# A change to a kernel

A Trainium2 kernel in raw Bass. Each change is traced through the code before it is run; then its result is given, and at the end why.

## The inputs

From the reference program:

~~~python
D_MODEL = 1024
BATCH = 1
SEQ = 512
DEPTH = 1
N_META = 16
CHUNK = 64
META_PAD = (-N_META) % CHUNK
DN_HEADS = 8
DN_DK = 128
DN_DV = 128
DN_QK = DN_HEADS * DN_DK
DN_VW = DN_HEADS * DN_DV
DN_CONV = 5
SC_WIDTH = 1024
SC_CONV = 3
D_FF = -(-8 * D_MODEL // (3 * 256)) * 256
RMS_EPS = 1e-6
L2_EPS = 1e-6
SPLIT_SIZES = [DN_QK, DN_QK, DN_VW, DN_VW, 2 * DN_HEADS, 2 * DN_HEADS,
               SC_WIDTH, SC_WIDTH, SC_WIDTH, D_MODEL, D_MODEL]
W_IN_COLS = sum(SPLIT_SIZES)
SPLIT_POINTS = list(np.cumsum(SPLIT_SIZES)[:-1].tolist())
DEPTH_2 = 2
EPS_RMS = 1e-6
EPS_LN = 1e-5
W_CONV = D_MODEL
CONV_K = 31
W_POOL = D_MODEL
POOL_WINDOWS = (2, 4, 8, 16)
POOL_GROUPS = len(POOL_WINDOWS)
POOL_GW = W_POOL // POOL_GROUPS
W_EVEN_IN = 3 * W_CONV + 2 * W_POOL
W_EVEN_MIX = W_CONV + W_POOL
LRU_HEADS = 12
LRU_HD = 128
W_LRU = LRU_HEADS * LRU_HD
LRU_CONV_K = 4
LRU_C = 8.0
N_EVEN = (DEPTH_2 + 1) // 2
N_ODD = DEPTH_2 // 2
_drawn_inputs = setup_inputs
def setup_inputs(seed=0):
    out = dict(first_inputs(seed))
    for name, value in second_inputs(seed + 1).items():
        if name != "x":
            out[name + "_2"] = value
    return out
def setup_inputs(seed=0):
    import zlib
    import numpy as np
    out = dict(_drawn_inputs(seed))
    spreads = {}
    factors = {'dn_norm_w': 7.421,
     'norm2_w': 3.879,
     'norm_even_2': 4.611,
     'conv_a_b_2': 8.0,
     'ln_a_g_2': 8.0,
     'ln_a_b_2': 33.067,
     'pool_b_2': 8.0,
     'norm_odd_2': 6.127,
     'b_rg_2': 64.0,
     'b_ig_2': 47.006,
     'final_norm_2': 7.984,
     'conv_c_b_2': 8.0}
    for name, (base, spread) in spreads.items():
        noise = np.random.default_rng([zlib.crc32(name.encode()), seed]).standard_normal(out[name].shape)
        drawn = base * np.exp(spread * noise) if base else spread * noise
        out[name] = __import__('jax').numpy.asarray(drawn.astype(out[name].dtype))
    for name, factor in factors.items():
        out[name] = (out[name] * factor).astype(out[name].dtype)
    return out
~~~

## The kernel

This version passes the check below. Parts that the changes do not touch are left out, as marked.

~~~python
from contextlib import ExitStack
import numpy as np
import concourse.bass as bass
from concourse import mybir
F32 = mybir.dt.float32
F32R = mybir.dt.float32r
BF16 = mybir.dt.bfloat16
ALU = mybir.AluOpType
ACT = mybir.ActivationFunctionType
P = 128
D = 1024
KT = D // P
SEQ = 512
# ... lines 14 to 16 left out
H = 8
CH = 128
NCH = SEQ // CH
NB = NCH + 1
# ... lines 21 to 46 left out
PARAMS = [("norm1", KT, 1), ("cq", H, 5), ("ck", H, 5), ("cv", H, 5), ("sc", KT, 3), ("dnn", 1, 1),
          ("norm2", KT, 1), ("fin1", KT, 1), ("even", KT, 1), ("ca", KT, 31), ("cab", KT, 1),
          ("lng", KT, 1), ("lnb", KT, 1), ("pb", KT, 1), ("psc", KT, 1), ("odd", KT, 1), ("cc", LT, 4),
          ("ccb", LT, 1), ("brg", LT, 1), ("big", LT, 1), ("lam", LT, 1), ("fin2", KT, 1)]
PAR = {}
NPAR = 0
for _name, _n, _k in PARAMS:
    PAR[_name] = (NPAR, _n, _k)
    NPAR += _n * _k
NPAR_PAD = NPAR + (-NPAR) % 8
CONSTS = ["ident", "ones", "ones128", "mean1024", "mean128", "uf", "vf", "ub", "vb", "nf", "nb"]
# ... lines 58 to 60 left out
SIDE = {1: [("ba", 0)], 2: [("bat", 0)], 3: [("gd", 0)], 4: [("dk", 0)], 5: [("kt", 0)], 6: [("n2", 0)],
        9: [("pg", 0)], 10: [("pk", 0)], 11: [("pg", 1)], 12: [("pk", 1)], 13: [("pg", 2), ("kt", 1)], 14: [("pk", 2), ("n2", 1)],
# ... lines 63 to 66 left out
class Signal:
    def __init__(self, sem, **parts):
        self.sem, self.base, n = sem, {}, 0
        for name, count in parts.items():
            self.base[name] = n
            n += count
    def at(self, part, n):
        return self.sem, self.base[part] + n
class Mark:
    def __init__(self, sem):
        self.sem = sem
    def at(self, n):
        return self.sem, n + 1
def build(nc, a, out):
    ctx = ExitStack()
    with ctx:
        def sem(name):
            return ctx.enter_context(nc.semaphore(name))
        start = nc.sbuf_base + (-nc.sbuf_base) % 32
        top = [start]
        def at(name, shape, offset, dt=F32):
            return nc.alloc_sbuf_tensor_at(name, shape, dt, offset=offset)
# ... lines 89 to 99 left out
        par = put("par", [P, NPAR_PAD])
        cf = put("cf", [P, len(CONSTS), P])
        small = put("small", [P, 128])
# ... lines 103 to 112 left out
        k_tok = z("k_tok", [P, 2, NCH, HG, P], 50688)
        v_tok = z("v_tok", [P, 2, NCH, HG, P], 67072)
# ... lines 115 to 121 left out
        n2 = z("n2", [P, NB, H], tb + 1600)
# ... lines 123 to 129 left out
        W = 103680
# ... lines 131 to 141 left out
        ksq = z("ksq", [P, NCH * HG, P], W2 + 4224)
# ... lines 143 to 159 left out
        zero = z("zero", [P, 344], W + 10560)
# ... lines 161 to 198 left out
        ps = ctx.enter_context(nc.psum_tensor("ps", [P, 8, 512], F32))
        def cmat(name):
            return cf[:, CIDX[name], :]
        def pcol(name, tile, tap=0):
            o, n, k = PAR[name]
            return par[:, o:o + n * k].rearrange("p (n k) -> p n k", k=k)[:, tile, tap:tap + 1]
        def row(i, n=SEQ, off=0):
            return tmp[:, i, off:off + n]
        def pair(v):
            return v.rearrange("p (b n) -> p b n", b=2)
        eps_col = small[:, 124:125]
        eps128_col = small[:, 125:126]
        eps5_col = small[:, 126:127]
        lam2 = small[:, 0:12]
        lamc = small[:, 112:124]
# ... lines 214 to 223 left out
        ss = Signal(sem("s_ss"), n1=1, q=H, z=H, n2=1, n3=2, mu=1, va=1, n4=1, fin=1)
        pg = Signal(sem("s_pg"), ba=1, bat=1, dk=1)
        ev = Signal(sem("s_ev"), z=KT, sc=KT, bsc=KT, bdn=KT, gu=FT, glu=KT, bval=KT,
                    agate=KT, bgate=KT, xr=LT, lru=2 * LT, lgate=LT)
        si = Signal(sem("s_si"), t=3 * H)
        rt = Signal(sem("s_rt"), n1=1, q=H, z=H, n2=1, n3=2, va=1, n4=1, lru=1, fin=1)
        sq = Signal(sem("s_sq"), n1=KT, q=H, z=H, out=KT, down=2 * KT, va=KT, mix=KT, lout=KT)
        hi = Signal(sem("s_rnd"), n1=KT, sc=KT, bdn=KT, n2=KT, gu=FT, n3=KT, bval=KT, bgate=KT, n4=KT,
                    xr=LT, lgate=LT)
        au = Signal(sem("s_au"), u=KT)
        ahi = Signal(sem("s_ahi"), a=KT)
# ... lines 235 to 242 stand in the diff
        ln = Signal(sem("s_ln"), su=KT, mu=1, c=KT, n=KT, a=KT)
        dv = Signal(sem("s_dv"), z=2 * KT, bsc=KT, bdn=2 * KT, out=KT, gu=FT, down=KT, glu=KT, pool=2 * 4, bgate=KT,
                    mix=KT, lru=LT, lgate=6 * LT, lout=KT)
        dp = Signal(sem("s_dp"), p=sum(j // 2 + 4 for j in range(KT)))
        dg = Signal(sem("s_dg"), halo=4, n2=1, zero=1, wlo=1, b=1, ch=20, lam=20)
        zr = Signal(sem("s_zr"), sc=1, bval=4, xr=2)
        lo = Signal(sem("s_rem"), n1=KT, sc=KT, bdn=KT, n2=KT, gu=FT, n3=KT, bval=KT, bgate=KT, n4=KT,
                    xr=LT, lgate=LT)
        zhi, zlo = Signal(sem("s_zhi"), z=KT), Signal(sem("s_zlo"), z=KT)
        alo = Signal(sem("s_alo"), a=KT)
        nr = Signal(sem("s_nr"), q=H)
        pz = Signal(sem("s_pz"), st=1, oT=1)
        m_gr, m_kk, m_qk, m_kt, m_ktm, m_vt, m_vtm = (Mark(sem(f"m_{n}")) for n in ("gr", "kk", "qk", "kt", "ktm", "vt", "vtm"))
        m_arg, m_a, m_p, m_kte, m_vte, m_vme, m_nc, m_sub = (Mark(sem(f"m_{n}")) for n in ("arg", "a", "p", "kte", "vte", "vme", "nc", "sub"))
# ... lines 257 to 295 left out
        def cell(tab, n, c, h0, count, width):
            return tab[0:n, c, h0:h0 + count].unsqueeze(2).to_broadcast([n, count, width])
# ... lines 298 to 308 left out
        def dve_bat(e):
            e.wait_ge(*pg.at("bat", 1))
            e.wait_ge(*hh.at("n1", KT))
# ... lines 312 to 314 left out
            dt = small[:, 16:32].unsqueeze(1).to_broadcast([P, NB, 16])
            e.tensor_copy(beta[:], ba[:, :, 0:16]).then_inc(dg.sem, 1)
            e.tensor_tensor(t0, ba[:, :, 16:32], dt, ALU.add).then_inc(dg.sem, 1)
            e.wait_ge(*dg.at("ch", 1))
            e.tensor_scalar(t[1], t[0], -1.0, None, ALU.mult).then_inc(dg.sem, 1)
            e.wait_ge(*dg.at("ch", 2))
            e.tensor_tensor(t[1], t[1], t[0], ALU.min).then_inc(dg.sem, 1)
        def dve_gd(e):
            t = [tmpc[:, i, :] for i in range(4)]
            t0 = t[0].rearrange("p (c n) -> p c n", c=NB)
            ea = small[:, 32:48].unsqueeze(1).to_broadcast([P, NB, 16])
            e.wait_ge(*ga.at("ex", 1))
            n = log1p(e, dg, "ch", 3, t[1], t[2], t[3])
            e.scalar_tensor_tensor(t[0], t[0], 0.0, t[1], ALU.max, ALU.add).then_inc(dg.sem, 1)
            e.wait_ge(*dg.at("ch", n + 1))
            e.wait_ge(*ga.at("eA", 1))
            e.scalar_tensor_tensor(gdec[:], t0, -1.0, ea, ALU.mult, ALU.mult).then_inc(dg.sem, 1)
            for _ in range(20 - n - 2):
                e.sem_inc(dg.sem, 1)
        def pe_pg(e, x):
            hf, h0, c = pair_of(x)
            for d in range(2):
# ... lines 337 to 342 left out
                for u in range(HG):
                    g = gdec[:, c, d * H + h0 + u:d * H + h0 + u + 1].to_broadcast([P, P])
                    mm = e.matmul(bankv(6 + d, P, P)[:, u], g, cmat("ub" if d else "uf"), start=True, stop=True)
# ... lines 346 to 359 left out
        def dve_pg(e, x):
            hf, h0, c = pair_of(x)
            for d in range(2):
                m = 2 * x + d
                e.wait_ge(*m_gr.at(m))
                if m < 2:
                    e.wait_ge(*lo.at("n1", KT))
                spilled(e, s_pP, m)
                for u in range(HG):
                    v = e.scalar_tensor_tensor(dec[:, d, u], bankv(6 + d, P, P)[:, u], gcol[:, c, d * H + h0 + u:d * H + h0 + u + 1],
                                               cmat("nb" if d else "nf"), ALU.subtract, ALU.add)
                v.then_inc(m_arg.sem, 1)
        def act_pg(e, x):
            for d in range(2):
                m = 2 * x + d
                e.wait_ge(*m_arg.at(m))
                if x == 0:
                    e.wait_ge(*lo.at("n1", KT))
# ... lines 378 to 430 left out
        def sub_part(e, hf, part):
# ... lines 432 to 445 left out
            for j in range(first, last):
# ... lines 447 to 449 left out
                e.tensor_tensor(prd, blk[:, j + 1:, j:j + 1].to_broadcast([P, k, w]), inv[:, j:j + 1, 0:w].to_broadcast([P, k, w]),
# ... lines 451 to 464 left out
        def pe_kt(e, hf):
            for i in range(HG):
# ... lines 467 to 470 left out
                elif hf:
                    e.wait_ge(*rt.at("q", HG))
                for c in range(NCH):
                    mm = e.transpose(ps[:, 4 + i % 2, c * P:(c + 1) * P], kT[:, h, toks(c + 1)], cmat("ident"))
                mm.then_inc(m_kt.sem, 1)
            e.wait_ge(*m_kte.at(HG * hf + 2))
            for i in range(HG):
                mm = e.transpose(ps[0:META, 4, i * P:(i + 1) * P], kT[:, HG * hf + i, 0:META], cmat("ident"))
            mm.then_inc(m_ktm.sem, 1)
        def dve_kt(e, hf):
            for i in range(HG):
                e.wait_ge(*m_kt.at(HG * hf + i))
                e.tensor_copy(k_tok[:, hf, :, i, :], ps[:, 4 + i % 2, :].rearrange("p (c n) -> p c n", c=NCH)).then_inc(m_kte.sem, 1)
        def act_kt(e, hf):
            e.wait_ge(*m_ktm.at(hf))
            e.wait_ge(*hh.at("n1", KT))
# ... lines 487 to 494 left out
        def dve_n2(e, hf):
            h = slice(HG * hf, HG * hf + HG)
            e.wait_ge(*m_ksq.at(2 * hf + 1))
            e.wait_ge(*dg.at("n2", 1))
            e.tensor_reduce(n2[:, 1:NB, h], ksq[:].rearrange("p (c u) m -> p c u m", u=HG), mybir.AxisListType.X, ALU.add).then_inc(m_nc.sem, 1)
            e.tensor_reduce(n2[0:META, 0, h], ksq_m[0:META], mybir.AxisListType.X, ALU.add).then_inc(m_nc.sem, 1)
            e.wait_ge(*m_nc.at(4 * hf + 1))
            e.tensor_scalar(n2[:, :, h], n2[:, :, h], 1e-6, None, ALU.add).then_inc(m_nc.sem, 1)
            e.wait_ge(*m_nc.at(4 * hf + 2))
            e.reciprocal(rn[:, :, h], n2[:, :, h]).then_inc(dg2.sem, 1)
# ... lines 505 to 510 left out
        def act_nk(e, hf):
            h = slice(HG * hf, HG * hf + HG)
            e.wait_ge(*m_nc.at(4 * hf + 2))
            e.activation(nk[:, :, h], n2[:, :, h], ACT.Sqrt).then_inc(m_nk.sem, 1)
        def pe_vt(e, p):
            for i in range(2):
                h = 2 * p + i
                e.wait_ge(*si.at("t", tile_of("v", h) + 1))
                if p == 0:
                    e.wait_ge(*m_mc.at(3))
                    e.wait_ge(*rt.at("q", H))
# ... lines 522 to 525 left out
                for c in range(NCH):
                    mm = e.transpose(ps[:, 4 + i, c * P:(c + 1) * P], vT[:, h, toks(c + 1)], cmat("ident"))
                mm.then_inc(m_vt.sem, 1)
            e.wait_ge(*m_vte.at(2 * p))
            for i in range(2):
                mm = e.transpose(ps[0:META, 4, i * P:(i + 1) * P], vT[:, 2 * p + i, 0:META], cmat("ident"))
            mm.then_inc(m_vtm.sem, 1)
        def dve_vt(e, p):
# ... lines 534 to 541 left out
            for i in range(2):
                h = 2 * p + i
                e.wait_ge(*m_vt.at(h))
                e.tensor_tensor(v_tok[:, h // HG, :, h % HG, :], ps[:, 4 + i, :].rearrange("p (c n) -> p c n", c=NCH),
                                nk[:, 1:NB, h:h + 1].to_broadcast([P, NCH, P]), ALU.mult).then_inc(m_vte.sem, 1)
# ... lines 547 to 549 left out
        def pe_mg(e):
            e.wait_ge(*rt.at("q", H))
            e.wait_ge(*m_kme.at(1))
            for h in range(H):
                g = gdec[0:META, 0, h:h + 1].to_broadcast([META, META])
                e.matmul(ps[0:META, 4, h * META:(h + 1) * META], g, cmat("uf")[0:META, 0:META], start=True, stop=True)
# ... lines 556 to 560 left out
        def dve_mg(e):
# ... lines 562 to 564 left out
            e.tensor_tensor(m_dec[0:META], m_dec[0:META], cmat("nf")[0:META, 0:META].unsqueeze(1).to_broadcast([META, H, META]), ALU.add).then_inc(m_mc.sem, 1)
# ... lines 566 to 578 left out
        def dve_msub(e):
# ... lines 580 to 585 left out
            for j in range(META - 1):
# ... lines 587 to 589 left out
                e.tensor_tensor(prd, blk[:, j + 1:, j:j + 1].to_broadcast([H, k, w]), inv[:, j:j + 1, 0:w].to_broadcast([H, k, w]), ALU.mult).then_inc(m_ms.sem, 1)
# ... lines 591 to 631 left out
        def blocks(t, odd):
            return t[:].rearrange("p u (n two b) -> p u two n b", two=2, b=BLK)[:, :, odd]
# ... lines 634 to 818 left out
        def act_on_sq(e, h):
            if h >= 2:
                e.wait_ge(*ss.at("z", h - 1))
# ... lines 822 to 826 left out
        def pe_on(e, h):
            e.wait_ge(*sq.at("z", h + 1))
            if h >= 2:
                e.wait_ge(*rt.at("z", h - 1))
            else:
                e.wait_ge(*ev.at("z", KT))
            e.matmul(ps[:, 6 + h % 2, :], cmat("mean128"), on_sq[h // HG][:, h % 2, :], start=True, stop=True).then_inc(ss.sem, 1)
        def act_on_rt(e, h):
            e.wait_ge(*ss.at("z", h + 1))
            if h >= 2:
                e.wait_ge(*dv.at("z", 2 * (h - 2) + 1))
            e.activation(on_r[h // HG][:, h % 2, :], ps[:, 6 + h % 2, :], ACT.Sqrt, bias=eps_col).then_inc(rt.sem, 1)
        def dve_on(e, h):
            r = on_r[h // HG][:, h % 2, :]
            e.wait_ge(*rt.at("z", h + 1))
            e.reciprocal(r, r).then_inc(rc.sem, 1)
            e.wait_ge(*rc.at("z", h + 1))
            e.scalar_tensor_tensor(oT[:, h, :], oT[:, h, :], pcol("dnn", 0), r, ALU.mult, ALU.mult).then_inc(dv.sem, 1)
# ... lines 845 to 862 left out
        def conv_step(e, k, t):
# ... lines 864 to 866 left out
            w = pcol("ca", k, TAPS - 1 - t)
            if t == 0:
                return e.tensor_scalar(acc, u_in[:, k, :], w, pcol("cab", k), ALU.mult, ALU.add)
# ... lines 870 to 878 left out
        def log1p(e, sig, part, n, y, t1, t2):
# ... lines 880 to 882 left out
            e.reciprocal(t2, t1).then_inc(sig.sem, 1)
# ... lines 884 to 902 left out
        def sp_program(e):
# ... lines 904 to 911 left out
            for n in range(len(TILES) + 1):
                if n < len(TILES):
                    load_unit(e, n + RAW)
                if n == 3:
                    e.wait_ge(*dg.at("zero", 1))
                    for t in (d_x, d_y):
                        e.dma_start(bass.AP(tensor=t, offset=0, ap=[[8256, P], [344, 24], [1, 344]]), zero[:].unsqueeze(1).to_broadcast([P, 24, 344])).then_inc(s_zf, 16)
# ... lines 919 to 943 left out
                    load_unit(e, BASE["z"] + RAW + 2 * (q - 4))
                    load_unit(e, BASE["z"] + RAW + 2 * (q - 4) + 1)
            for u in range(BASE["z"] + RAW + KT, NU):
                load_unit(e, u)
            for k in range(0, KT, 2):
# ... lines 949 to 954 stand in the diff
            e.wait_ge(s_cst, 64)
            e.wait_ge(*ad.at("n1", KT - 1))
            for b, (t0, t1) in enumerate(BOTH):
                mm = e.matmul(ps[:, 4 + b, 0:HALF], cmat("mean1024"), cacc[:, 0, t0:t1], start=True, stop=True)
            mm.then_inc(ss.sem, 1)
            for n in range(len(TILES) + 1):
                if n < len(TILES):
                    if n == 0:
                        e.wait_ge(*dg.at("halo", 4))
                    if n >= 2:
                        e.wait_ge(*cv.at("t", 4 * (n - 1)))
                    gemm(e, n, [ps[:, 2 * (n % 2) + v, 0:HALF + 4] for v in range(2)], TAP5, hp_hi, hp_lo, K8,
                         ready=(lambda k: lo.at("n1", k + 1)) if n == 0 else None).then_inc(s_pe, 1)
                i = query(n - 2)
                if i is not None:
                    e.wait_ge(*sq.at("q", i + 1))
                    if i >= 1:
                        e.wait_ge(*rt.at("q", i))
# ... lines 973 to 975 left out
                    for v in range(2):
                        mm = e.matmul(ps[:, 4 + v, 0:HALF], cmat("ones128"), sqv[:, i % 2, v * HALF:(v + 1) * HALF], start=True, stop=True)
                    mm.then_inc(ss.sem, 1)
                for task, arg in SIDE.get(n, ()):
                    if task == "ba":
                        e.wait_ge(*dg.at("wlo", 1))
# ... lines 982 to 987 left out
                    if task == "bat":
                        e.wait_ge(*ga.at("bac", 1))
                        for c in range(NB):
                            t0 = META + (c - 1) * CH if c else 0
                            mm = e.transpose(ps[:, 6, 32 * c:32 * c + 32], ba_f[:, t0:t0 + P], cmat("ident")[0:32, 0:32])
                        mm.then_inc(pg.sem, 1)
                    if task == "dk":
                        e.wait_ge(*dg.at("ch", 20))
                        for i, mats in enumerate((("uf", "ub"), ("vf", "vb"), ("ones", "ones"))):
                            for d in range(2):
                                e.matmul(decays()[:, i, 1:NB, d * H:(d + 1) * H], cmat(mats[d]), gdec[:, 1:NB, d * H:(d + 1) * H], start=True, stop=True)
                            mm = e.matmul(decays()[:, i, 0, :], cmat(mats[0])[0:META, :], gdec[0:META, 0, :], start=True, stop=True)
# ... lines 1000 to 1066 left out
                gemm(e, BASE["bdn"] + 2 * j + 1, [ps[:, 2 * (j % 2) + 1, :]], ALL, od_hi, od_lo, K8,
                     ready=(lambda k: zlo.at("z", k + 1)) if j == 0 else None).then_inc(s_pe, 1)
            e.wait_ge(*dv.at("bdn", 2 * 7 + 1))
            for j in range(KT):
                if j >= 4:
                    e.wait_ge(*dv.at("out", j - 3))
# ... lines 1073 to 1079 stand in the diff
                    e.wait_ge(*ev.at("gu", j - 1))
                gemm(e, BASE["gu"] + 2 * j, [ps[:, 2 * (j % 2), :]], TOK, h_hi, h_lo, K8,
                     ready=(lambda k: lo.at("n2", k + 1)) if j == 0 else None).then_inc(s_pe, 1)
                if j >= 2:
                    e.wait_ge(*dv.at("gu", j - 1))
                gemm(e, BASE["gu"] + 2 * j + 1, [ps[:, 2 * (j % 2) + 1, :]], TOK, h_hi, h_lo, K8).then_inc(s_pe, 1)
            e.wait_ge(*dv.at("gu", FT))
            for j in range(KT):
                if j >= 4:
                    e.wait_ge(*dv.at("down", j - 3))
                for p, (k0, n) in enumerate(((0, 8), (8, 8), (16, 6))):
# ... lines 1091 to 1098 stand in the diff
                    e.wait_ge(*dv.at("glu", j - 1))
                gemm(e, BASE["glu"] + 2 * j, [ps[:, 2 * (j % 2), :]], TOK, h_hi, h_lo, K8,
                     ready=(lambda k: lo.at("n3", k + 1)) if j == 0 else None).then_inc(s_pe, 1)
                if j >= 2:
                    e.wait_ge(*ev.at("glu", j - 1))
                gemm(e, BASE["glu"] + 2 * j + 1, [ps[:, 2 * (j % 2) + 1, :]], TOK, h_hi, h_lo, K8).then_inc(s_pe, 1)
# ... lines 1105 to 1122 left out
            for j in range(KT):
                e.wait_ge(*(ev.at("bgate", j - 3) if j >= 4 else ev.at("agate", j + 5)))
                gemm(e, BASE["bgate"] + j, [ps[:, j % 4, :]], TOK, h_hi, h_lo, K8).then_inc(s_pe, 1)
                if j == 1:
                    e.wait_ge(*ln.at("su", KT))
                    e.matmul(ps[:, 4, :], cmat("mean1024"), row(6), start=True, stop=True).then_inc(ss.sem, 1)
                if j == 2:
                    e.wait_ge(*ad.at("va", KT))
                    e.matmul(ps[:, 5, :], cmat("mean1024"), row(7), start=True, stop=True).then_inc(ss.sem, 1)
            e.wait_ge(*ev.at("bgate", KT))
            for j in range(KT):
                if j >= 4:
                    e.wait_ge(*dv.at("mix", j - 3))
                gemm(e, BASE["mix"] + 2 * j, [ps[:, j % 4, :]], ALL, mx_hi, mx_lo, K8, True, False,
                     ready=(lambda k: alo.at("a", k + 1)) if j == 0 else None).then_inc(s_pe, 1)
# ... lines 1138 to 1144 stand in the diff
                    e.wait_ge(*ev.at("xr", j - 3))
# ... lines 1146 to 1152 stand in the diff
                for q in range(3):
                    for g in range(2):
                        mm = gemm(e, BASE["lru"] + j, [ps[:, 2 * q + g, :]], ALL, xc_hi, xc_lo, [(2 * q + g, 3 * j + q)],
                                  ready=lambda k: lo.at("xr", k + 1))
                mm.then_inc(s_pe, 1)
            for j in range(LT):
                e.wait_ge(*(ev.at("lgate", j - 3) if j >= 4 else ev.at("lru", 2 * LT)))
                gemm(e, BASE["lgate"] + j, [ps[:, j % 4, :]], TOK, h_hi, h_lo, K8).then_inc(s_pe, 1)
            e.wait_ge(*ev.at("lgate", LT))
            for j in range(KT):
                if j >= 4:
                    e.wait_ge(*dv.at("lout", j - 3))
                gemm(e, BASE["lout"] + 2 * j, [ps[:, j % 4, :]], ALL, xc_hi, xc_lo, K8, True, False,
                     ready=(lambda k: lo.at("lgate", k + 1)) if j == 0 else None).then_inc(s_pe, 1)
# ... lines 1167 to 1173 stand in the diff
            for k in range(KT):
                e.wait_ge(s_x[k // 2], 16)
                if k > 2:
                    e.wait_ge(*ad.at("n1", k - 2))
                e.activation(cacc[:, 0, :] if k == 0 else sqv[:, k % 2, :], x_in[:, k, :], ACT.Square).then_inc(sq.sem, 1)
            round_unit(e, 0)
# ... lines 1180 to 1182 left out
            e.wait_ge(*ss.at("n1", 1))
            e.activation(pair(rrow[:]), ps[:, 4:6, 0:HALF], ACT.Sqrt, bias=eps_col).then_inc(rt.sem, 1)
            for k in range(KT):
                e.wait_ge(*hh.at("n1", k + 1))
                e.activation(h_hi[:, k, :], hf0[:, k % 2, :], ACT.Copy).then_inc(hi.sem, 1)
            for n in range(len(TILES) + 2):
                if n < len(TILES):
# ... lines 1190 to 1195 left out
                    e.activation(pair(cacc[:, n % 2, :]), ps[:, b:b + 2, 0:HALF], ACT.Copy, scale=pcol(QKV[what][0], h)).then_inc(m_tap.sem, 1)
# ... lines 1197 to 1201 left out
                if i is not None:
                    e.wait_ge(*si.at("t", n))
                    e.wait_ge(*ad.at("n1", KT - 1))
                    if i >= 2:
                        e.wait_ge(*ss.at("q", i - 1))
                    e.activation(sqv[:, i % 2, :], qT[:, h, :], ACT.Square).then_inc(sq.sem, 1)
                i = query(n - 2)
                if i is not None:
                    e.wait_ge(*ss.at("q", i + 1))
                    if i >= 2:
                        e.wait_ge(*nr.at("q", i - 1))
                    e.activation(pair(rbuf[:, i % 2, :]), ps[:, 4:6, 0:HALF], ACT.Sqrt, bias=eps128_col).then_inc(rt.sem, 1)
                for task, arg in SIDE.get(n, ()):
# ... lines 1215 to 1217 left out
                    if task == "bat":
                        e.wait_ge(*dg.at("b", 1))
                        e.activation(beta[:], beta[:], ACT.Sigmoid).then_inc(ga.sem, 1)
                        e.activation(small[:, 32:48], small[:, 0:16], ACT.Exp).then_inc(ga.sem, 1)
                        e.wait_ge(*dg.at("ch", 3))
# ... lines 1223 to 1229 left out
                    if task == "n2":
# ... lines 1231 to 1313 left out
            e.wait_ge(*lo.at("bdn", KT))
            for j in range(KT):
                round_unit(e, BASE["out"] + j + 2)
                e.wait_ge(*dv.at("out", j + 1))
                if j >= 3:
# ... lines 1319 to 1325 stand in the diff
            for j in range(FT + 1):
                if j < FT:
                    round_unit(e, BASE["gu"] + 2 * j + 2)
                    e.wait_ge(s_pe, BASE["gu"] + 2 * j + 1)
                    if j >= 2:
# ... lines 1331 to 1337 left out
            e.wait_ge(*dg.at("lam", 3))
            e.activation(row(1, LT), row(1, LT), ACT.Exp).then_inc(ga.sem, 1)
            for j in range(KT):
                for p in range(3):
                    round_unit(e, BASE["down"] + 3 * j + p + 2)
                e.wait_ge(*dv.at("down", j + 1))
                if j >= 3:
                    e.wait_ge(*ad.at("down", 2 * (j - 2)))
# ... lines 1346 to 1354 stand in the diff
            for j in range(KT):
                round_unit(e, BASE["glu"] + 2 * j + 2)
                round_unit(e, BASE["glu"] + 2 * j + 3)
                e.wait_ge(s_pe, BASE["glu"] + 2 * j + 2)
                if j >= 2:
# ... lines 1360 to 1375 left out
            for j in range(KT + 1):
# ... lines 1377 to 1385 left out
                if j == 1:
                    for k in range(KT):
                        e.wait_ge(*ln.at("c", k + 1))
                        if k >= 2:
                            e.wait_ge(*ad.at("va", k - 1))
                        e.activation(row(4 + k % 2), uc[:, k, :], ACT.Square).then_inc(sq.sem, 1)
                if j == 2:
                    e.wait_ge(*ss.at("va", 1))
                    e.activation(row(7), ps[:, 5, :], ACT.Sqrt, bias=eps5_col).then_inc(rt.sem, 1)
                if 3 <= j <= 6:
                    for k in (2 * j - 6, 2 * j - 5):
                        e.wait_ge(*ln.at("n", k + 1))
                        e.activation(uc[:, k, :], uc[:, k, :], ACT.Silu, bias=pcol("lnb", k), scale=pcol("lng", k)).then_inc(au.sem, 1)
# ... lines 1399 to 1404 left out
            for j in range(KT):
                round_unit(e, BASE["mix"] + 2 * j + 2)
                round_unit(e, BASE["mix"] + 2 * j + 3)
                e.wait_ge(*dv.at("mix", j + 1))
                if j >= 3:
# ... lines 1410 to 1416 stand in the diff
            e.wait_ge(*lo.at("n4", KT))
            e.wait_ge(*zr.at("xr", 2))
            for j in range(LT + 1):
                if j < LT:
                    round_unit(e, BASE["xr"] + j + 2)
# ... lines 1422 to 1428 left out
            for j in range(4):
                round_unit(e, BASE["lru"] + j + 2)
                e.wait_ge(s_pe, BASE["lru"] + j + 1)
                for q in range(3):
# ... lines 1433 to 1435 left out
                    e.activation(row(q), ps[:, 2 * q, :], ACT.Sigmoid, bias=pcol("brg", c)).then_inc(ev.sem, 1)
                    if j >= 1:
                        e.wait_ge(*dv.at("lru", 3 * (j - 1) + q + 1))
                    e.activation(row(3 + q), ps[:, 2 * q + 1, :], ACT.Sigmoid, bias=pcol("big", c)).then_inc(ev.sem, 1)
# ... lines 1440 to 1447 left out
            e.activation(rt_t[:], hs[:], ACT.Sqrt, scale=-1.0).then_inc(rt.sem, 1)
# ... lines 1449 to 1460 left out
            for j in range(KT):
                round_unit(e, BASE["lout"] + 2 * j + 2)
                round_unit(e, BASE["lout"] + 2 * j + 3)
                e.wait_ge(*dv.at("lout", j + 1))
                if j >= 3:
# ... lines 1466 to 1472 stand in the diff
                e.memset(t[:, :, T1 + 2:T1 + 4].bitcast(F32), 0.0).then_inc(dg.sem, 1)
            e.memset(n2[:], 1.0).then_inc(dg.sem, 1)
            e.memset(zero[:], 0.0).then_inc(dg.sem, 1)
            for k in range(1, KT):
                e.wait_ge(*sq.at("n1", k + 1))
                if k > 1:
                    e.wait_ge(*ad.at("n1", k - 1))
# ... lines 1480 to 1483 left out
            e.wait_ge(*rt.at("n1", 1))
            e.reciprocal(rrow[:], rrow[:]).then_inc(rc.sem, 1)
            e.wait_ge(*rc.at("n1", 1))
            for k in range(KT):
                if k > 1:
                    e.wait_ge(*lo.at("n1", k - 1))
                e.scalar_tensor_tensor(hf0[:, k % 2, :], x_in[:, k, :], pcol("norm1", k), rrow[:], ALU.mult, ALU.mult).then_inc(hh.sem, 1)
            e.wait_ge(*ga.at("wba", 1))
            e.tensor_tensor(wba_lo[:], wba[:], wba_hi[:].bitcast(F32), ALU.subtract).then_inc(dg.sem, 1)
            for n in range(len(TILES) + 1):
                i = query(n - 3)
                if i is not None:
                    e.wait_ge(*rt.at("q", i + 1))
                    e.reciprocal(rbuf[:, i % 2, :], rbuf[:, i % 2, :]).then_inc(rc.sem, 1)
                for task, arg in SIDE.get(n, ()):
# ... lines 1499 to 1504 left out
                    if task == "n2":
# ... lines 1506 to 1522 left out
                if n < len(TILES):
# ... lines 1524 to 1526 left out
                    for t in range(1, 5):
                        if t > 1:
                            e.wait_ge(*cv.at("t", 4 * n + t - 1))
                        e.scalar_tensor_tensor(acc, ps[:, b:b + 2, t:t + HALF], pcol(QKV[what][0], h, t), acc, ALU.mult, ALU.add).then_inc(cv.sem, 1)
# ... lines 1531 to 1557 left out
            for j in range(KT):
# ... lines 1559 to 1567 left out
                e.tensor_scalar(v, row(1, SEQ, 3), pcol("sc", j), None, ALU.mult).then_inc(cv.sem, 1)
                for t in (1, 2):
                    e.wait_ge(*cv.at("sc", 5 * j + 1 + t))
                    e.scalar_tensor_tensor(v, row(1, SEQ, 3 + t), pcol("sc", j, t), v, ALU.mult, ALU.add).then_inc(cv.sem, 1)
# ... lines 1572 to 1588 left out
            for j in range(KT + 1):
                if j < KT:
                    e.wait_ge(s_pe, BASE["out"] + j + 1)
                    e.tensor_tensor(x[:, j, :], x_res[:, j, :], ps[:, j % 4, :], ALU.add).then_inc(dv.sem, 1)
                if j >= 2:
                    e.wait_ge(*sq.at("out", j))
                    if j >= 3:
# ... lines 1596 to 1607 stand in the diff
                if j >= 2:
                    e.wait_ge(*lo.at("gu", j - 1))
                e.tensor_tensor(row(2 + j % 2), row(j % 2), ps[:, 2 * (j % 2) + 1, :], ALU.mult).then_inc(dv.sem, 1)
            e.wait_ge(*lo.at("gu", FT))
            o = PAR["lam"][0]
            t = [row(r, LT) for r in range(4)]
            e.tensor_scalar(t[0], par[:, o:o + LT], -1.0, None, ALU.mult).then_inc(dg.sem, 1)
            e.wait_ge(*dg.at("lam", 1))
            e.tensor_scalar(t[1], t[0], -1.0, None, ALU.mult).then_inc(dg.sem, 1)
            e.wait_ge(*dg.at("lam", 2))
            e.tensor_tensor(t[1], t[1], t[0], ALU.min).then_inc(dg.sem, 1)
            e.wait_ge(*ga.at("lam", 1))
            n = log1p(e, dg, "lam", 3, t[1], t[2], t[3])
            e.scalar_tensor_tensor(t[0], t[0], 0.0, t[1], ALU.max, ALU.add).then_inc(dg.sem, 1)
# ... lines 1622 to 1627 stand in the diff
                    e.tensor_tensor(x[:, j, :], x[:, j, :], ps[:, j % 4, :], ALU.add).then_inc(dv.sem, 1)
                if j >= 2:
                    e.wait_ge(*sq.at("down", 2 * j))
                    if j >= 3:
# ... lines 1632 to 1655 stand in the diff
                e.wait_ge(*dv.at("glu", j // 2 + 1))
                conv_steps(e, 16 * j, 16)
            for r in range(4):
                e.memset(row(r, 16), 0.0).then_inc(zr.sem, 1)
            e.wait_ge(*zr.at("bval", 4))
            e.wait_ge(*dv.at("glu", KT))
            n = 0
            for j in range(KT):
# ... lines 1664 to 1675 left out
                cnt = small[:, 48 + 16 * (j // 2):64 + 16 * (j // 2)]
# ... lines 1677 to 1681 left out
            for j in range(4):
                e.wait_ge(s_pe, BASE["pool"] + j + 1)
                for o in range(2):
                    e.tensor_scalar(yb[:, 2 * j + o, :], ps[:, 2 * (j % 2) + o, :], pcol("pb", 2 * j + o), pcol("psc", 2 * j + o), ALU.add, ALU.mult).then_inc(dv.sem, 1)
# ... lines 1686 to 1688 left out
            for j in range(KT):
# ... lines 1690 to 1701 left out
                if j == 1:
                    e.wait_ge(*ss.at("mu", 1))
# ... lines 1704 to 1707 left out
                    for k in range(KT):
                        e.wait_ge(*sq.at("va", k + 1))
                        if k:
                            e.wait_ge(*ad.at("va", k))
# ... lines 1712 to 1714 left out
                if j == 2:
                    e.wait_ge(*rt.at("va", 1))
                    e.reciprocal(row(7), row(7)).then_inc(rc.sem, 1)
                    e.wait_ge(*rc.at("va", 1))
# ... lines 1719 to 1726 left out
            for j in range(KT + 1):
                if j < KT:
                    e.wait_ge(s_pe, BASE["mix"] + 2 * j + 2)
                    e.tensor_tensor(x[:, j, :], x[:, j, :], ps[:, j % 4, :], ALU.add).then_inc(dv.sem, 1)
                if j >= 2:
                    e.wait_ge(*sq.at("mix", j))
                    if j >= 3:
# ... lines 1734 to 1745 stand in the diff
            e.wait_ge(*zr.at("xr", 2))
            for j in range(LT):
                e.wait_ge(*ev.at("xr", j + 1))
                e.tensor_scalar(xc[:, j, :], row(j % 2), pcol("cc", j), pcol("ccb", j), ALU.mult, ALU.add).then_inc(cv.sem, 1)
                for t in range(1, 4):
                    e.wait_ge(*cv.at("xr", 4 * j + t))
                    e.scalar_tensor_tensor(xc[:, j, :], row(j % 2, SEQ, t), pcol("cc", j, t), xc[:, j, :], ALU.mult, ALU.add).then_inc(cv.sem, 1)
# ... lines 1753 to 1756 left out
            e.wait_ge(*rt.at("lru", 1))
# ... lines 1758 to 1774 left out
            for j in range(KT + 1):
                if j < KT:
                    e.wait_ge(s_pe, BASE["lout"] + 2 * j + 2)
                    e.tensor_tensor(x[:, j, :], x[:, j, :], ps[:, j % 4, :], ALU.add).then_inc(dv.sem, 1)
                if j >= 2:
                    e.wait_ge(*sq.at("lout", j))
                    if j >= 3:
# ... lines 1782 to 1791 stand in the diff
            for k in range(KT):
                e.wait_ge(*hi.at("n1", k + 1))
                e.tensor_tensor(h_lo[:, k, :], hf0[:, k % 2, :], h_hi[:, k, :].bitcast(F32), ALU.subtract).then_inc(lo.sem, 1)
            e.memset(st[:, 1], 0.0).then_inc(pz.sem, 1)
            for n in range(len(TILES) + 1):
# ... lines 1797 to 1799 left out
                if i is not None:
                    e.wait_ge(*rc.at("q", i + 1))
# ... lines 1802 to 1847 left out
            for k in range(KT):
                e.wait_ge(*hi.at("n2", k + 1))
# ... lines 1850 to 1860 left out
            for k in range(KT):
                e.wait_ge(*hi.at("n3", k + 1))
# ... lines 1863 to 1885 left out
            for k in range(KT):
                e.wait_ge(*hi.at("n4", k + 1))
# ... lines 1888 to 1918 left out
def weight_stream(i):
# ... lines 1920 to 1928 left out
    mix, odd, lo = tiles_of(f["w_out_even_2"][0]), tiles_of(f["w_in_odd_2"][0]), tiles_of(f["w_out_odd_2"][0])
    rg, ig = f["w_rg_2"][0], f["w_ig_2"][0]
    s = {
# ... lines 1932 to 1940 left out
        "xr": list(odd[:LT]), "lru": [[w[3 * g + q] for q in range(3) for w in (rg, ig)] for g in range(4)],
        "lgate": list(odd[LT:]), "lout": [lo[t, k:k + 8] for t in range(KT) for k in (0, 8)],
    }
    return units_of([u for name, n in UNITS for u in s[name]])
def params(i):
    src = {"norm1": "norm1_w", "sc": "sc_conv_w", "dnn": "dn_norm_w", "norm2": "norm2_w", "fin1": "final_norm_w",
           "even": "norm_even_2", "ca": "conv_a_w_2", "cab": "conv_a_b_2", "lng": "ln_a_g_2", "lnb": "ln_a_b_2",
           "pb": "pool_b_2", "psc": "pool_scale_2", "odd": "norm_odd_2", "cc": "conv_c_w_2", "ccb": "conv_c_b_2",
           "brg": "b_rg_2", "big": "b_ig_2", "lam": "lru_lambda_2", "fin2": "final_norm_2"}
    out = np.zeros((P, NPAR_PAD), np.float32)
    for name, n, k in PARAMS:
# ... lines 1952 to 1954 left out
        else:
            v = np.asarray(i[src[name]])
        o = PAR[name][0]
        out[:, o:o + n * k] = v.reshape(k, n, P).transpose(2, 1, 0).reshape(P, n * k)
    return out
def constants():
    r = np.arange(P)
    row, col = r[:, None], r[None, :]
    one = np.ones((P, P), np.float32)
    m = {"ident": row == col, "ones": one, "ones128": one * P, "mean1024": one / D, "mean128": one / P,
         "uf": row <= col, "vf": row > col, "ub": row >= col, "vb": row < col}
    m["nf"], m["nb"] = NEG * (row > col), NEG * (row < col)
    return np.stack([m[n].astype(np.float32) for n in CONSTS], 1)
def kernel(**inputs):
# ... lines 1969 to 1972 left out
    small = np.ones((P, 128), np.float32)
    small[:, 124:127] = [EPS, P * EPS, 1e-5]
    small[:, 0:16] = i["A_log"].reshape(1, 16)
    small[:, 16:32] = i["dt_bias"].reshape(1, 16)
    for g, w in enumerate(POOLW):
        small[:, 48 + 16 * g:64 + 16 * g] = 1.0 / np.minimum(np.arange(1, 17), w)
    wba = np.zeros((P, KT, P), np.float32)
    wba[:, :, 0:32] = i["w_in"][0][:, 4 * D:4 * D + 32].reshape(KT, P, 32).transpose(1, 0, 2)
    arrays = {
# ... lines 1982 to 1984 left out
        "par": params(i), "cf": constants(), "small": small,
# ... lines 1986 to 1993 left out
~~~

## The check

Each version is built for the chip and then run in the instruction-level simulator with its race detector on. The run must end, and the outputs must be finite and agree with the reference within bounds. A version can fail by a data race, a semaphore race, a deadlock, NaN or inf, wrong values, a read of memory that it has not written, or a refusal by the build. The simulator fills memory that was never written with NaN and refuses most reads of bytes that still belong to an earlier tile.

## Change 1, to the kernel above

~~~diff
--- before.py
+++ after.py
@@ -235,8 +235,10 @@
         ga = Signal(sem("s_ga"), wba=1, bac=1, sig=1, eA=1, ex=1, dk=3, lam=1)
         te = Signal(sem("s_te"), te=2 * LT)
         ad = Signal(sem("s_ad"), n1=KT - 1, out=KT - 1, down=2 * KT - 2, va=KT, mix=KT - 1, lout=KT - 1)
-        rc = Signal(sem("s_rc"), n1=1, q=H, z=H, n2=1, n3=4, va=1, n4=1, fin=1)
+        rc = Signal(sem("s_rc"), n1=1, q=H, z=H, n2=1, n3=5, va=1, n4=1, fin=1)
         hh = Signal(sem("s_hh"), n1=KT, n2=KT, n3=KT, n4=KT, fin=KT)
+        tb_ = Signal(sem("s_spread"), n2=1, n3=2, n4=1, fin=1)
+        s_g2 = sem("s_g2")
         x0 = Signal(sem("s_fin1x"), x0=KT)
         cv = Signal(sem("s_cv"), t=12 * H, sc=5 * KT, xr=4 * LT)
         cl = Signal(sem("s_cl"), c=KT * (TAPS + 1))
@@ -949,6 +951,14 @@
                 e.wait_ge(*hh.at("fin", k + 2))
                 e.dma_start(out[:, k:k + 2, :], x[:, k:k + 2, :]).then_inc(s_out, 16)
             e.wait_ge(s_out, 16 * KT // 2)
+        def pe_cols(e, src, col):
+            for c in range(NCH):
+                mm = e.matmul(ps[:, 4, col + c:col + c + 1], src[:, c * P:(c + 1) * P], cmat("mean1024")[:, 0:1], start=True, stop=True)
+            return mm
+        def pe_spread(e, bank, col):
+            for c in range(NCH):
+                mm = e.matmul(ps[:, bank, c * P:(c + 1) * P], small[:, col + c:col + c + 1].to_broadcast([P, P]), cmat("ident"), start=True, stop=True)
+            return mm
         def pe_program(e):
             for q in range(XP):
                 e.wait_ge(s_x[q], 16)
@@ -1073,7 +1083,9 @@
                 gemm(e, BASE["out"] + j, [ps[:, j % 4, :]], ALL, me_hi, me_lo, K8,
                      ready=(lambda k: lo.at("bdn", k + 1)) if j == 0 else None).then_inc(s_pe, 1)
             e.wait_ge(*ad.at("out", KT - 1))
-            e.matmul(ps[:, 4, :], cmat("mean1024"), row(4), start=True, stop=True).then_inc(ss.sem, 1)
+            pe_cols(e, row(4), 0).then_inc(ss.sem, 1)
+            e.wait_ge(*rc.at("n2", 1))
+            pe_spread(e, 5, 16).then_inc(tb_.sem, 1)
             e.wait_ge(*dv.at("out", KT))
             for j in range(FT):
                 if j >= 2:
@@ -1091,8 +1103,11 @@
                     gemm(e, BASE["down"] + 3 * j + p, [ps[:, j % 4, :]], ALL, y_hi, y_lo, [(t, k0 + t) for t in range(n)], p == 0, p == 2,
                          ready=(lambda k: lo.at("gu", k + 1)) if j == 0 else None).then_inc(s_pe, 1)
             e.wait_ge(*ad.at("down", 2 * KT - 2))
-            e.matmul(ps[:, 4, :], cmat("mean1024"), row(7), start=True, stop=True).then_inc(ss.sem, 1)
-            e.matmul(ps[:, 5, :], cmat("mean1024"), row(4), start=True, stop=True).then_inc(ss.sem, 1)
+            pe_cols(e, row(7), 0).then_inc(ss.sem, 1)
+            pe_cols(e, row(4), 4).then_inc(ss.sem, 1)
+            e.wait_ge(*rc.at("n3", 5))
+            pe_spread(e, 5, 32).then_inc(tb_.sem, 1)
+            pe_spread(e, 6, 16).then_inc(tb_.sem, 1)
             e.wait_ge(*dv.at("down", KT))
             for j in range(KT):
                 if j >= 2:
@@ -1138,7 +1153,9 @@
                 gemm(e, BASE["mix"] + 2 * j + 1, [ps[:, j % 4, :]], ALL, mx_hi, mx_lo, [(t, KT + t) for t in range(KT)], False, True,
                      ready=(lambda k: lo.at("bgate", k - KT + 1)) if j == 0 else None).then_inc(s_pe, 1)
             e.wait_ge(*ad.at("mix", KT - 1))
-            e.matmul(ps[:, 4, :], cmat("mean1024"), row(4), start=True, stop=True).then_inc(ss.sem, 1)
+            pe_cols(e, row(4), 0).then_inc(ss.sem, 1)
+            e.wait_ge(*rc.at("n4", 1))
+            pe_spread(e, 5, 16).then_inc(tb_.sem, 1)
             e.wait_ge(*dv.at("mix", KT))
             for j in range(LT):
                 if j >= 4:
@@ -1146,7 +1163,7 @@
                 gemm(e, BASE["xr"] + j, [ps[:, j % 4, :]], TOK, h_hi, h_lo, K8,
                      ready=(lambda k: lo.at("n4", k + 1)) if j == 0 else None).then_inc(s_pe, 1)
             e.wait_ge(*ev.at("xr", LT))
-            e.wait_ge(*rt.at("n4", 1))
+            e.wait_ge(*hh.at("n4", KT))
             for j in range(4):
                 if j >= 1:
                     e.wait_ge(*ev.at("lru", 6 * j))
@@ -1167,7 +1184,9 @@
                 gemm(e, BASE["lout"] + 2 * j + 1, [ps[:, j % 4, :]], ALL, xc_hi, xc_lo, [(t, KT + t) for t in range(4)], False, True,
                      ready=(lambda k: lo.at("lgate", k + 1)) if j == 0 else None).then_inc(s_pe, 1)
             e.wait_ge(*ad.at("lout", KT - 1))
-            e.matmul(ps[:, 4, :], cmat("mean1024"), row(4), start=True, stop=True).then_inc(ss.sem, 1)
+            pe_cols(e, row(4), 0).then_inc(ss.sem, 1)
+            e.wait_ge(*rc.at("fin", 1))
+            pe_spread(e, 5, 16).then_inc(tb_.sem, 1)
         def act_program(e):
             e.dma_start(small[:], a["small"]).then_inc(s_cst, 16)
             e.dma_start(par[:], a["par"]).then_inc(s_cst, 16)
@@ -1319,7 +1338,7 @@
                     e.wait_ge(*ad.at("out", j - 2))
                 e.activation(row(4) if j == 0 else row(2 + j % 2), x[:, j, :], ACT.Square).then_inc(sq.sem, 1)
             e.wait_ge(*ss.at("n2", 1))
-            e.activation(row(3), ps[:, 4, :], ACT.Sqrt, bias=eps_col).then_inc(rt.sem, 1)
+            e.activation(small[:, 16:20], ps[:, 4, 0:4], ACT.Sqrt, bias=eps_col).then_inc(rt.sem, 1)
             for k in range(KT):
                 e.wait_ge(*hh.at("n2", k + 1))
                 e.activation(h_hi[:, k, META:T1], row(k % 2), ACT.Copy).then_inc(hi.sem, 1)
@@ -1346,9 +1365,9 @@
                 e.activation(row(4) if j == 0 else row(2 + j % 2), x[:, j, :], ACT.Square).then_inc(sq.sem, 1)
                 e.activation(row(7) if j == 0 else row(5 + j % 2), x[:, j, :], ACT.Square, scale=pcol("fin1", j)).then_inc(sq.sem, 1)
             e.wait_ge(*ss.at("n3", 2))
-            e.activation(row(5), ps[:, 5, :], ACT.Sqrt, bias=eps_col).then_inc(rt.sem, 1)
+            e.activation(small[:, 16:20], ps[:, 4, 4:8], ACT.Sqrt, bias=eps_col).then_inc(rt.sem, 1)
             e.wait_ge(*rc.at("n3", 3))
-            e.activation(row(3), row(7), ACT.Sqrt, bias=eps_col).then_inc(rt.sem, 1)
+            e.activation(small[:, 28:32], small[:, 24:28], ACT.Sqrt, bias=eps_col).then_inc(rt.sem, 1)
             for k in range(KT):
                 e.wait_ge(*hh.at("n3", k + 1))
                 e.activation(h_hi[:, k, META:T1], row(k % 2), ACT.Copy).then_inc(hi.sem, 1)
@@ -1410,7 +1429,7 @@
                     e.wait_ge(*ad.at("mix", j - 2))
                 e.activation(row(4) if j == 0 else row(2 + j % 2), x[:, j, :], ACT.Square).then_inc(sq.sem, 1)
             e.wait_ge(*ss.at("n4", 1))
-            e.activation(row(3), ps[:, 4, :], ACT.Sqrt, bias=eps_col).then_inc(rt.sem, 1)
+            e.activation(small[:, 16:20], ps[:, 4, 0:4], ACT.Sqrt, bias=eps_col).then_inc(rt.sem, 1)
             for k in range(KT):
                 e.wait_ge(*hh.at("n4", k + 1))
                 e.activation(h_hi[:, k, META:T1], row(k % 2), ACT.Copy).then_inc(hi.sem, 1)
@@ -1466,7 +1485,7 @@
                     e.wait_ge(*ad.at("lout", j - 2))
                 e.activation(row(4) if j == 0 else row(2 + j % 2), x[:, j, :], ACT.Square).then_inc(sq.sem, 1)
             e.wait_ge(*ss.at("fin", 1))
-            e.activation(row(3), ps[:, 4, :], ACT.Sqrt, bias=eps_col).then_inc(rt.sem, 1)
+            e.activation(small[:, 16:20], ps[:, 4, 0:4], ACT.Sqrt, bias=eps_col).then_inc(rt.sem, 1)
         def dve_program(e):
             for t in (hp_hi, hp_lo):
                 e.memset(t[:, :, 0:2].bitcast(F32), 0.0).then_inc(dg.sem, 1)
@@ -1596,12 +1615,12 @@
                         e.wait_ge(*ad.at("out", j - 2))
                     e.tensor_tensor(row(4), row(4), row(2 + (j - 1) % 2), ALU.add).then_inc(ad.sem, 1)
             e.wait_ge(*rt.at("n2", 1))
-            e.reciprocal(row(3), row(3)).then_inc(rc.sem, 1)
-            e.wait_ge(*rc.at("n2", 1))
+            e.reciprocal(small[:, 16:20], small[:, 16:20]).then_inc(rc.sem, 1)
+            e.wait_ge(*tb_.at("n2", 1))
             for k in range(KT):
                 if k > 1:
                     e.wait_ge(*lo.at("n2", k - 1))
-                e.scalar_tensor_tensor(row(k % 2), x[:, k, :], pcol("norm2", k), row(3), ALU.mult, ALU.mult).then_inc(hh.sem, 1)
+                e.scalar_tensor_tensor(row(k % 2), x[:, k, :], pcol("norm2", k), ps[:, 5, :], ALU.mult, ALU.mult).then_inc(hh.sem, 1)
             for j in range(FT):
                 e.wait_ge(*ev.at("gu", j + 1))
                 e.wait_ge(s_pe, BASE["gu"] + 2 * j + 2)
@@ -1622,6 +1641,8 @@
             e.wait_ge(*dg.at("lam", n + 1))
             e.tensor_scalar(lamc, t[0], -4.0, None, ALU.mult)
             e.tensor_scalar(lam2, t[0], -8.0, None, ALU.mult).then_inc(dg.sem, 1)
+            o, o2 = PAR["fin1"][0], PAR["even"][0]
+            e.tensor_tensor(small[:, 36:44], par[:, o:o + KT], par[:, o2:o2 + KT], ALU.mult).then_inc(s_g2, 1)
             for j in range(KT + 1):
                 if j < KT:
                     e.wait_ge(s_pe, BASE["down"] + 3 * j + 3)
@@ -1632,24 +1653,28 @@
                         e.wait_ge(*ad.at("down", 2 * (j - 2)))
                     e.tensor_tensor(row(4), row(4), row(2 + (j - 1) % 2), ALU.add).then_inc(ad.sem, 1)
                     e.tensor_tensor(row(7), row(7), row(5 + (j - 1) % 2), ALU.add).then_inc(ad.sem, 1)
+            c = [small[:, 16 + 4 * i:20 + 4 * i] for i in range(5)]
             e.wait_ge(*rt.at("n3", 1))
-            e.reciprocal(row(5), row(5)).then_inc(rc.sem, 1)
+            e.reciprocal(c[0], c[0]).then_inc(rc.sem, 1)
             e.wait_ge(*rc.at("n3", 1))
-            e.tensor_tensor(row(6), row(5), row(5), ALU.mult).then_inc(rc.sem, 1)
+            e.tensor_tensor(c[1], c[0], c[0], ALU.mult).then_inc(rc.sem, 1)
             e.wait_ge(*rc.at("n3", 2))
-            e.tensor_tensor(row(7), row(6), ps[:, 4, :], ALU.mult).then_inc(rc.sem, 1)
-            for k in range(2):
-                e.scalar_tensor_tensor(x[:, k, :], x[:, k, :], pcol("fin1", k), row(5), ALU.mult, ALU.mult).then_inc(x0.sem, 1)
+            e.tensor_tensor(c[2], c[1], ps[:, 4, 0:4], ALU.mult).then_inc(rc.sem, 1)
             e.wait_ge(*rt.at("n3", 2))
-            e.reciprocal(row(3), row(3)).then_inc(rc.sem, 1)
+            e.reciprocal(c[3], c[3]).then_inc(rc.sem, 1)
             e.wait_ge(*rc.at("n3", 4))
+            e.tensor_tensor(c[4], c[3], c[0], ALU.mult).then_inc(rc.sem, 1)
+            e.wait_ge(s_g2, 1)
+            e.wait_ge(*tb_.at("n3", 1))
             for k in range(KT):
                 if k > 1:
                     e.wait_ge(*lo.at("n3", k - 1))
-                e.wait_ge(*x0.at("x0", k + 1))
-                e.scalar_tensor_tensor(row(k % 2), x[:, k, :], pcol("even", k), row(3), ALU.mult, ALU.mult).then_inc(hh.sem, 1)
-                if k + 2 < KT:
-                    e.scalar_tensor_tensor(x[:, k + 2, :], x[:, k + 2, :], pcol("fin1", k + 2), row(5), ALU.mult, ALU.mult).then_inc(x0.sem, 1)
+                e.scalar_tensor_tensor(row(k % 2), x[:, k, :], small[:, 36 + k:37 + k], ps[:, 5, :], ALU.mult, ALU.mult).then_inc(hh.sem, 1)
+            e.wait_ge(*tb_.at("n3", 2))
+            e.wait_ge(*hh.at("n3", KT))
+            for k in range(KT):
+                e.scalar_tensor_tensor(x[:, k, :], x[:, k, :], pcol("fin1", k), ps[:, 6, :], ALU.mult, ALU.mult).then_inc(x0.sem, 1)
+            e.wait_ge(*x0.at("x0", KT))
             for j in range(KT):
                 e.wait_ge(*ev.at("glu", j + 1))
                 e.tensor_tensor(u_in[:, j, :], row(j % 2), ps[:, 2 * (j % 2), :], ALU.mult).then_inc(dv.sem, 1)
@@ -1734,12 +1759,12 @@
                         e.wait_ge(*ad.at("mix", j - 2))
                     e.tensor_tensor(row(4), row(4), row(2 + (j - 1) % 2), ALU.add).then_inc(ad.sem, 1)
             e.wait_ge(*rt.at("n4", 1))
-            e.reciprocal(row(3), row(3)).then_inc(rc.sem, 1)
-            e.wait_ge(*rc.at("n4", 1))
+            e.reciprocal(small[:, 16:20], small[:, 16:20]).then_inc(rc.sem, 1)
+            e.wait_ge(*tb_.at("n4", 1))
             for k in range(KT):
                 if k > 1:
                     e.wait_ge(*lo.at("n4", k - 1))
-                e.scalar_tensor_tensor(row(k % 2), x[:, k, :], pcol("odd", k), row(3), ALU.mult, ALU.mult).then_inc(hh.sem, 1)
+                e.scalar_tensor_tensor(row(k % 2), x[:, k, :], pcol("odd", k), ps[:, 5, :], ALU.mult, ALU.mult).then_inc(hh.sem, 1)
             e.wait_ge(*lo.at("n4", KT))
             for r in range(2):
                 e.memset(row(r, 3), 0.0).then_inc(zr.sem, 1)
@@ -1782,10 +1807,10 @@
                         e.wait_ge(*ad.at("lout", j - 2))
                     e.tensor_tensor(row(4), row(4), row(2 + (j - 1) % 2), ALU.add).then_inc(ad.sem, 1)
             e.wait_ge(*rt.at("fin", 1))
-            e.reciprocal(row(3), row(3)).then_inc(rc.sem, 1)
-            e.wait_ge(*rc.at("fin", 1))
+            e.reciprocal(small[:, 16:20], small[:, 16:20]).then_inc(rc.sem, 1)
+            e.wait_ge(*tb_.at("fin", 1))
             for k in range(KT):
-                e.scalar_tensor_tensor(x[:, k, :], x[:, k, :], pcol("fin2", k), row(3), ALU.mult, ALU.mult).then_inc(hh.sem, 1)
+                e.scalar_tensor_tensor(x[:, k, :], x[:, k, :], pcol("fin2", k), ps[:, 5, :], ALU.mult, ALU.mult).then_inc(hh.sem, 1)
         def pool_program(e):
             split_unit(e, 0)
             split_unit(e, 1)
~~~

### Trace

1. Hunks in order.
 - Signals: `rc` n3 goes 4 to 5; new `tb_` (n2=1, n3=2, n4=1, fin=1) and `s_g2`.
 - New helpers `pe_cols` (bank 4, columns col..col+3) and `pe_spread` (a whole bank, from `small` columns).
 - PE at n2, n3, n4, fin: row matmuls become column matmuls, plus spreads into bank 5 and, for n3, bank 6.
 - PE before `lru`: wait `rt.n4 1` becomes `hh.n4 KT`.
 - ACT: the Sqrt outputs move to `small[:, 16:20]` and `small[:, 28:32]`.
 - DVE: reciprocals on `small`; `ps[:, 5, :]` replaces `row(3)`; new product in `small[:, 36:44]`; the n3 chain is rewritten and the `x0` loop moved.

2. `pe_cols` arithmetic. A matmul gives lhsT.T @ rhs. lhsT is `src[:, c*P:(c+1)*P]`, [128,128], and rhs is `cmat("mean1024")[:, 0:1]`, [128,1] filled with 1/1024. Output [128,1] at partition m is the mean for token 128c+m. c=0 writes column col, c=3 writes col+3. Operands are F32 in SBUF, output F32 in PSUM, within one bank. Each has start=True; per the Trainium skill's PSUM page that clears bits and not data, so the second group at columns 4..7 does not destroy columns 0..3. Nothing accumulates, so cleared bits cost nothing.

3. `pe_spread` arithmetic. lhsT[k,m] = s[k] for every m, rhs = identity, so out[m,n] = s[n]. For c=0..3 the bank holds token 128c+n at column 128c+n on every partition, which is the layout of the old row. The zero-step lhsT has the same form as `gdec[...].to_broadcast([P, P])` in `pe_pg`, an F32 SBUF operand whose dim 0 is the full 128 partitions. Layout and legality close.

4. Does `small` have live data in the reused columns? 0:12 is `lam2`, 112:124 `lamc`, 124:127 the epsilons, 48:112 the pool counts. 16:32 is `dt`, read in `dve_bat` at n=2. 32:48 is `ea`, last read in `dve_gd` at n=4, whose increment precedes the `dk` matmuls. The new writes are 16:20 at n2, n4 and fin, 16:36 at n3 and 36:44 for the product. 16+4*4=32, so c[4] is 32:36 and stops where 36:44 starts. None reaches 48. The `dt` read feeds the decays and thereby everything before `out`, so it ends before ACT's n2 Sqrt.

5. n2 chain. PE after `ad.out 7`: `pe_cols` into bank 4, `ss.n2`. ACT waits it, writes 16:20, `rt.n2`. DVE waits, reciprocal in place, `rc.n2`. PE waits `rc.n2 1`, spreads into bank 5, `tb_.n2`. DVE waits `tb_.at("n2", 1)` = 1 and reads bank 5. This implies DVE's own reciprocal finished. The increment on the fourth matmul covers the first three, since the Trainium skill's TensorE page has matmuls complete in program order. Is there a cycle? ACT needs nothing from `tb_` before its Sqrt, and PE's next wait is `dv.out KT`, already issued by DVE before `rt.n2`. No cycle.

6. Does PE overwrite bank 5 while DVE still reads it for `hh.n2`? PE goes on to `gu` in banks 2*(j%2) and +1, so 0..3, then `down` in j%4. Next bank-4 write is after `ad.down 14`, which DVE posts after its `hh` loop; the next bank-5 write is later still. Closed.

7. n3 values. `ps[:, 4, 0:4]` is the mean of (fin1·x)² from `row(7)`, and 4:8 the mean of x² from `row(4)`. ACT takes 4:8 with eps into c[0], as the old code took bank 5. DVE: c[0] reciprocal (rc 1), c[1]=c[0]² (rc 2), c[2]=c[1]·mean (rc 3) in 24:28. ACT waits `rc.at("n3", 3)`, sqrt of 24:28 plus eps into 28:32, which is c[3]. DVE waits `rt.at("n3", 2)`, reciprocal (rc 4), c[4]=c[3]·c[0] (rc 5). Five increments agree with n3=5, and the later va, n4 and fin bases move with it. Each dependent DVE op has a wait on its producer in between.

8. n3 spreads. PE waits rc n3 5, so both sources are complete: 32:36 into bank 5 (tb_ n3 1), 16:20 into bank 6 (n3 2). `hh` = x·(fin1·even)·(r2·r), the old product regrouped. The old `x0` gave x·fin1·r with r in `row(5)`; the new one uses bank 6 = c[0]. The product `small[:, 36:44]` has 8 columns from KT=8 entries of each parameter; `pcol` for k=1 tap is o+tile, so column 36+k matches k. `s_g2` is awaited before its first read. `t[1]` and `o` are finished with before the reassignment of `o`; `c` is newly bound, and later printed DVE uses are not of the old value. Hidden lines that use `c` cannot be checked.

9. In-place x. The old loop scaled x first; the new one must read unscaled x eight times. `e.wait_ge(*hh.at("n3", KT))` sits before the scaling loop, so the write after read closes. `x0` still receives 8 increments, and `x0 KT` is waited before `glu`, so the `mix` addition reads settled x.

10. Is there a deadlock at n3? The k>1 iterations wait `lo.n3 k-1`, which Pool posts after ACT's `hi`, which follows `hh`. PE may sit in glu waiting `ready` on `lo.n3`; both spreads precede that in PE order, so `tb_.n3 2` arrives. ACT is past its Sqrts. No cycle.

11. Bank 6 read by DVE while PE proceeds. glu uses banks 0..3, and at j=2 PE waits `dv.at("glu", 1)`, which DVE posts only after `x0 KT`. Lines 1105 to 1122 are not printed, but they stand behind that wait. Bank 4 was read by DVE for c[2] before rc 3, ahead of them as well. The two n3 groups share bank 4, yet ACT waits `ss.n3 2` and DVE's read follows ACT's `rt`; no two engines meet there.

12. n4. The prior reads of banks 4 and 5 (mean, variance) feed `mix`, so they finish first. Then `lru` writes banks 2q+g = 0..5, including 4 and 5, while DVE's `hh.n4` reads bank 5. The new `e.wait_ge(*hh.at("n4", KT))` covers all eight reads; ACT's bank-4 read is upstream through `rt`, `rc`, `tb_`. The dropped `rt.n4` wait is thus implied.

13. fin. lru's ACT reads of 4 and 5 precede lgate through `ev.lru 2*LT`. Columns in 4, spread in 5, DVE in-place x, then `hh.fin` drives the output DMA. The total for `tb_` is 5, matching the declared sum.

14. Column reuse of 16:20. ACT at n3 overwrites what PE read for the n2 spread: ACT waits `ss.n3 2`, raised by PE after that spread completed. n4 and fin have the same shape. Rows 4 and 7 are rewritten only after ACT has passed the `ss` of the column matmuls. Old `row(3)`, `row(5)` and `row(6)` only lose accesses.

15. New DVE operands: `scalar_tensor_tensor` takes one PSUM tensor, one SBUF tensor and a [P,1] SBUF scalar; the c[2] product has one PSUM input. That satisfies the one-PSUM-input limit. The F32 column matmul with N=1 has no stated minimum.

16. Weighing: no fault found. The riskiest new access is DVE's long read of bank 5 during n4 ahead of lru's writes there, closed by `hh.at("n4", KT)`; next is x scaled in place, closed by `hh.at("n3", KT)`. What remains is hidden lines and matmul numerics, both minor. The forecast is a pass.

Verdict before the run: it passes the check (chance of passing: 90 in 100).

### Result

The version passed the check. It also gave the right result on a Trainium2 chip.

## Why change 1 passed

A near version deadlocked:

~~~text
DeadlockException: Deadlock detected!
simulate(): machine quiescent with 60 timeline(s) still parked — deadlock:
  core 0 I-13693: parked on SemWait { wait: SyncWait { sync_type: semaphore, id: 137, ant_name: Some("s_rem"), wait_mode: sem_ge_imm, wait_value: Some(55), wait_reg: None }, receive_overhead_ns: 29 }
  core 0 I-13715: 
~~~

From that version to this one:

~~~diff
--- before.py
+++ after.py
@@ -239,4 +239,5 @@
         hh = Signal(sem("s_hh"), n1=KT, n2=KT, n3=KT, n4=KT, fin=KT)
         tb_ = Signal(sem("s_spread"), n2=1, n3=2, n4=1, fin=1)
+        s_g2 = sem("s_g2")
         x0 = Signal(sem("s_fin1x"), x0=KT)
         cv = Signal(sem("s_cv"), t=12 * H, sc=5 * KT, xr=4 * LT)
@@ -246,5 +247,5 @@
                     mix=KT, lru=LT, lgate=6 * LT, lout=KT)
         dp = Signal(sem("s_dp"), p=sum(j // 2 + 4 for j in range(KT)))
-        dg = Signal(sem("s_dg"), halo=4, n2=1, zero=1, wlo=1, b=1, ch=20, lam=20, g2=1)
+        dg = Signal(sem("s_dg"), halo=4, n2=1, zero=1, wlo=1, b=1, ch=20, lam=20)
         zr = Signal(sem("s_zr"), sc=1, bval=4, xr=2)
         lo = Signal(sem("s_rem"), n1=KT, sc=KT, bdn=KT, n2=KT, gu=FT, n3=KT, bval=KT, bgate=KT, n4=KT,
@@ -1642,5 +1643,5 @@
             e.tensor_scalar(lam2, t[0], -8.0, None, ALU.mult).then_inc(dg.sem, 1)
             o, o2 = PAR["fin1"][0], PAR["even"][0]
-            e.tensor_tensor(small[:, 36:44], par[:, o:o + KT], par[:, o2:o2 + KT], ALU.mult).then_inc(dg.sem, 1)
+            e.tensor_tensor(small[:, 36:44], par[:, o:o + KT], par[:, o2:o2 + KT], ALU.mult).then_inc(s_g2, 1)
             for j in range(KT + 1):
                 if j < KT:
@@ -1664,5 +1665,5 @@
             e.wait_ge(*rc.at("n3", 4))
             e.tensor_tensor(c[4], c[3], c[0], ALU.mult).then_inc(rc.sem, 1)
-            e.wait_ge(*dg.at("g2", 1))
+            e.wait_ge(s_g2, 1)
             e.wait_ge(*tb_.at("n3", 1))
             for k in range(KT):
~~~

The wait for the product in `small[:, 36:44]` must be on a count that really arrives. Here it has its own semaphore: one `then_inc(s_g2, 1)`, then `e.wait_ge(s_g2, 1)`.

The near version put `g2=1` behind `lam=20` in `dg`. The parts before `g2` sum to 4+1+1+1+1+20+20 = 48, so its wait needs 49. The `ch` part is filled by `for _ in range(20 - n - 2): e.sem_inc(dg.sem, 1)`. The `lam` part, with the same start `log1p(e, dg, "lam", 3, ...)`, stops after n+2 increments, with no padding printed. With the product's own increment the total is 28+n+2+1, short of 49 for any n below 18. The body of `log1p` is left out, but the deadlock fits that shortfall.

DVE then likely stops before its first `hh` increment of n3. Pool never posts the matching remainder. The message shows `s_rem` awaited at 55: 8+8+8+8+22 = 54, so this is `lo.at("n3", 1)`, likely PE at the first `glu` unit. The message does not name the engine.

The rule comes from the code: `Signal` reserves counts but does not produce them, so a part placed last, after an unfilled one, cannot be reached if it has no more counts than are missing.

The trace in hindsight. The closest step is 8, with "`s_g2` is awaited before its first read"; it did not ask why `dg` was not used, nor note that `lam` declares 20 counts but makes n+2. Step 4 has one false detail: it puts `dve_gd` at n=4, but `SIDE` lists `("gd", 0)` under 3 and `("dk", 0)` under 4. The ordering it draws from this still holds. Recounts hold: `rc` n3 has 5 increments, `tb_` totals 5, and `x0` gets 8. Steps 8 and 11 touch left-out lines (later uses of `c`, lines behind the `glu` wait). The pass settles those, and the N=1 matmul doubt of step 15, in the simulator; the separate chip result shows the latter also runs there.

To carry over. When a wait is added on a part placed last in a shared counting semaphore, add up the increments really made by every earlier part, padding included, and compare with the declared counts; a part declared larger than its increments makes the later wait unreachable if all the increments really made stay below the count it waits for.
